# A change to a kernel

A Trainium2 kernel in raw Bass. Each change is traced through the code before it is run; then its result is given, and at the end why.

## The inputs

From the reference program:

~~~python
D_MODEL = 2048
BATCH = 1
SEQ = 256
DEPTH = 1
DEC_BATCH = 8
DEC_SEQ = 1
PAST_LEN = 1024
PAGE_SIZE = 128
N_HEADS = 8
HEAD_DIM = 64
V_DIM = 2 * HEAD_DIM
ATTN_QK = N_HEADS * 2 * HEAD_DIM
ATTN_WIDTH = N_HEADS * V_DIM
D_CONV = 1024
CONV_WIDTH = 3
D_FF = 5632
ROPE_THETA = 500000.0
ROT_DIM = HEAD_DIM // 4
Q_BLOCK = 128
LN_EPS = 1e-5
NEG_INF = -1e30
DEEPNORM_ALPHA = (2.0 * DEPTH) ** 0.25
DEEPNORM_BETA = (8.0 * DEPTH) ** -0.25
SPLIT_SIZES = (ATTN_QK, ATTN_QK, ATTN_WIDTH, D_CONV, D_CONV, D_CONV, D_MODEL, D_MODEL)
SPLIT_OFFSETS = [int(o) for o in np.cumsum(SPLIT_SIZES)[:-1]]
D_IN = int(sum(SPLIT_SIZES))
kernel_name = 'hybrid_diffattn_shortconv_macaron_deepnorm_step'
_drawn_inputs = setup_inputs
def setup_inputs(seed: int = 0) -> dict:
    key = jax.random.key(seed)
    ks = jax.random.split(key, 24)
    n_pages = PAST_LEN // PAGE_SIZE
    n_used = DEC_BATCH * n_pages
    n_pool = n_used + (n_used + 3) // 4
    def nrm(k, shape, scale):
        return jax.random.normal(k, shape, jnp.float32) * scale
    return {
        'x_prompt': nrm(ks[0], (BATCH, SEQ, D_MODEL), 1.0),
        'x_sample': nrm(ks[1], (DEC_BATCH, DEC_SEQ, D_MODEL), 1.0),
        'cache_k': nrm(ks[2], (DEPTH, n_pool, PAGE_SIZE, N_HEADS, V_DIM), 1.0),
        'cache_v': nrm(ks[3], (DEPTH, n_pool, PAGE_SIZE, N_HEADS, V_DIM), 1.0),
        'state_conv': nrm(ks[4], (DEPTH, DEC_BATCH, CONV_WIDTH - 1, D_CONV), 1.0),
        'page_table': jax.random.permutation(ks[5], n_pool)[:n_used].reshape(DEC_BATCH, n_pages).astype(jnp.int32),
        'ln_g': 1.0 + nrm(ks[6], (DEPTH, 3, D_MODEL), 0.02),
        'ln_b': nrm(ks[7], (DEPTH, 3, D_MODEL), 0.02),
        'ffn1_w_gate': nrm(ks[8], (DEPTH, D_MODEL, D_FF), D_MODEL ** -0.5),
        'ffn1_w_up': nrm(ks[9], (DEPTH, D_MODEL, D_FF), D_MODEL ** -0.5),
        'ffn1_w_down': nrm(ks[10], (DEPTH, D_FF, D_MODEL), D_FF ** -0.5 * DEEPNORM_BETA),
        'w_in': nrm(ks[11], (DEPTH, D_MODEL, D_IN), D_MODEL ** -0.5),
        'conv_w': nrm(ks[12], (DEPTH, CONV_WIDTH, D_CONV), CONV_WIDTH ** -0.5),
        'lambda_q1': nrm(ks[13], (DEPTH, HEAD_DIM), 0.1),
        'lambda_k1': nrm(ks[14], (DEPTH, HEAD_DIM), 0.1),
        'lambda_q2': nrm(ks[15], (DEPTH, HEAD_DIM), 0.1),
        'lambda_k2': nrm(ks[16], (DEPTH, HEAD_DIM), 0.1),
        'subln_g': 1.0 + nrm(ks[17], (DEPTH, V_DIM), 0.02),
        'w_attn_out': nrm(ks[18], (DEPTH, ATTN_WIDTH, D_MODEL), ATTN_WIDTH ** -0.5 * DEEPNORM_BETA),
        'w_conv_out': nrm(ks[19], (DEPTH, D_CONV, D_MODEL), D_CONV ** -0.5 * DEEPNORM_BETA),
        'w_o': nrm(ks[20], (DEPTH, D_MODEL, D_MODEL), D_MODEL ** -0.5 * DEEPNORM_BETA),
        'ffn2_w_gate': nrm(ks[21], (DEPTH, D_MODEL, D_FF), D_MODEL ** -0.5),
        'ffn2_w_up': nrm(ks[22], (DEPTH, D_MODEL, D_FF), D_MODEL ** -0.5),
        'ffn2_w_down': nrm(ks[23], (DEPTH, D_FF, D_MODEL), D_FF ** -0.5 * DEEPNORM_BETA),
    }
def setup_inputs(seed=0):
    import zlib
    import numpy as np
    out = dict(_drawn_inputs(seed))
    spreads = {}
    factors = {'lambda_q1': 7.841, 'lambda_k1': 8.0, 'lambda_q2': 7.725, 'lambda_k2': 8.0, 'subln_g': 8.0}
    for name, (base, spread) in spreads.items():
        noise = np.random.default_rng([zlib.crc32(name.encode()), seed]).standard_normal(out[name].shape)
        drawn = base * np.exp(spread * noise) if base else spread * noise
        out[name] = __import__('jax').numpy.asarray(drawn.astype(out[name].dtype))
    for name, factor in factors.items():
        out[name] = (out[name] * factor).astype(out[name].dtype)
    return out
~~~

## The kernel

This version passes the check below. Parts that the changes do not touch are left out, as marked.

~~~python
import itertools
from contextlib import ExitStack, contextmanager
import numpy as np
import concourse.bass as bass
from concourse import mybir
ALU = mybir.AluOpType
ACT = mybir.ActivationFunctionType
F32 = mybir.dt.float32
F32R = mybir.dt.float32r
I32 = mybir.dt.int32
AX = mybir.AxisListType.X
P = 128
D = 2048
T = 256
B = 8
N = T + B
F = 5632
HEADS, HD, VD = 8, 64, 128
DC = 1024
PAGE, PAGES = 128, 8
DT, FT, AT = D // P, F // P, DC // P
KC, MC = 2, 4
RING = 4
LEAD = 3
WARM = 9
WC = MC * P
ALPHA = 2.0 ** 0.25
# ... lines 28 to 40 stand in the diff
NEG = -1e30
ROT = 8
SLOTS = PAGES + 1
PT = 2
PAGE_SLOTS = 9
SEQS = 4
GROUPS = B // SEQS
HEAD_STATS = 22
LATE = DT - MC
# ... lines 50 to 56 left out
    def add(self, by=1):
# ... lines 58 to 84 left out
def program(nc, a, out):
    with ExitStack() as ctx:
# ... lines 87 to 98 left out
        TILE = N * 4
# ... lines 100 to 117 left out
        y_norm = shifted("y_norm", [P, DT, N], F32, x_at + DT * TILE)
# ... lines 119 to 122 left out
        ident = at("ident", [P, P])
        ones = at("ones", [P, P])
# ... lines 125 to 135 left out
        shift = at("shift", [P, N])
        mean_at = top
        mean = at("mean", [P, N])
        mean_sq = at("mean_sq", [P, N])
        rstd = at("rstd", [P, N])
# ... lines 141 to 151 left out
        EVEN, ODD, EARLY = RAW + 6, LATE // 2 * (RAW + 6) + 40, 3328
        NEXT, LOW, PAIR = RAW + 62, 640, 1296
# ... lines 154 to 158 left out
        def raw_tile(t, lo, cols):
            if t < LATE:
                first = 2 * PAIR + EARLY * lo + ODD * (t % 2) + EVEN * (t // 2)
            else:
                pair, k = divmod(t - LATE, KC)
                first = PAIR * pair + LOW * lo + NEXT * k
            return raw[:, first:first + cols]
        def early_columns(lo):
            first = 2 * PAIR + EARLY * lo
# ... lines 168 to 239 left out
        ps = ctx.enter_context(nc.psum_tensor("ps", [P, 8, 512], F32))
# ... lines 241 to 265 left out
        dve_step = sem("dve_step")
# ... lines 267 to 275 left out
        ln_mean = sem("ln_mean")
        ln_mean_sq = sem("ln_mean_sq")
        ln_inverse = sem("ln_inverse")
        ln_spread = sem("ln_spread")
        ln_centred = sem("ln_centred")
        pe_centred = sem("pe_centred")
        ln_spread_copied = sem("ln_spread_copied")
# ... lines 283 to 286 left out
        y_from_act = sem("y_from_act")
        y_from_dve = sem("y_from_dve")
        y_from_pool = sem("y_from_pool")
        ln_mean_copied = sem("ln_mean_copied")
# ... lines 291 to 358 left out
        y_stored = sem("y_stored")
# ... lines 360 to 384 left out
        SOFTMAX = [K_MULT[PAGES_K // 2 - 1] + 2, K_MULT[-1] + 2]
# ... lines 386 to 410 left out
        def _(sp):
            n = Count()
            def chunk(w, k0, col):
                sp.wait_ge(w_lo_ready, n.add())
                s = (n.n - 1) % RING
                src = w[k0 * P:(k0 + KC) * P, bass.ds(col, WC)].rearrange("(k p) n -> p k n", p=P)
                sp.dma_start(w_raw[:, s], src).then_inc(w_landed[s], 16)
            def x_pair(i):
                two = slice(KC * i, KC * (i + 1))
                sp.dma_start(y_norm[:, two], a["x_t"][:, two]).then_inc(x_in[i], 16)
# ... lines 421 to 454 left out
            def out_proj(w, chunks):
                with loop(sp, OUT_PAIRS, (n, 2 * chunks)) as i:
                    out_pair(w, chunks, i)
            def page_numbers(order, first, count):
                return nc.values_load_multi_w_load_instructions(
                    page_ids[0:1, order, first:first + count], engines=[mybir.EngineType.SP],
                    min_val=0, max_val=a["cache_k"].shape[1] - 1)[1]
            def page(cache, number, i):
                slot = i % PAGE_SLOTS
                sp.dma_start(kv_ring[:, slot], cache[0, bass.ds(number, 1)].rearrange("a k h e -> (a k) (h e)")
                             ).then_inc(kv_landed[slot], 16)
            numbers = {}
            def pages(x):
                for i, (_, kind, n_) in enumerate(PAGE_ORDER):
                    if PAGE_LOAD[i] != x:
                        continue
                    if i == 0:
                        sp.wait_ge(page_ids_in, 32)
                        sp.wait_ge(ln_mean, 1)
# ... lines 474 to 476 left out
                    if i >= PAGE_SLOTS:
                        _, was, m = PAGE_ORDER[i - PAGE_SLOTS]
                        if was == "k":
                            sp.wait_ge(k_free, m + 1)
                        else:
                            sp.wait_ge(v_free, m // SEQS + 1)
# ... lines 483 to 487 left out
                    pages((p - 2) * K_CH + c)
            x = 0
            for _, _, w, col, chunks in PANELS:
                for c in range(chunks):
                    chunk(a[w][0], KC * c, col)
                    pages(x)
                    x += 1
# ... lines 495 to 511 stand in the diff
        def _(pool):
            nc.gpsimd.memset(ones[:], 1.0).then_inc(made, 1)
            nc.gpsimd.memset(ident[:], 0.0).then_inc(made, 1)
            nc.gpsimd.memset(eps[:, 0:1], LN_EPS / ALPHA ** 2).then_inc(made, 1)
            nc.gpsimd.memset(eps[:, 1:2], LN_EPS).then_inc(made, 1)
            nc.gpsimd.memset(pick[:], 0.0).then_inc(made, 1)
            pool.wait_ge(made, 5)
            nc.gpsimd.affine_select(out=ident[:], in_=ident[:], compare_op=ALU.not_equal, fill=1.0, base=0,
                                    pattern=[[-1, P]], channel_multiplier=1).then_inc(made, 1)
            for g in range(GROUPS):
                for part in range(2):
                    if part == 1:
                        pool.wait_ge(made, 7 + 2 * g)
                    nc.gpsimd.affine_select(out=pick[:, g], in_=pick[:, g], compare_op=ALU.not_equal, fill=1.0,
                                            base=-(2 * g + part) * HEADS, pattern=[[-1, HEADS], [-P // SEQS, SEQS]],
# ... lines 527 to 536 left out
            def query(b):
                pool.dma_start(q_bcast[:, b % SEQS], q_scratch[b:b + 1].broadcast_to([P, DC])
                               ).then_inc(qb_landed[b % SEQS], 16)
            def gather_rotated(z):
                for half, c in itertools.product(range(2), range(2)):
                    first = c * HD + half * ROT
                    pool.dma_start(rot[c * HD:(c + 1) * HD, half], z[first:first + ROT, :, 0:T]).then_inc(rot_in, 16)
            def put_back(k, z):
                pool.wait_ge(roped, k)
                for half, c in itertools.product(range(2), range(2)):
                    first = c * HD + half * ROT
                    pool.dma_start(z[first:first + ROT, :, 0:T], rot[c * HD:(c + 1) * HD, half]).then_inc(rot_back, 16)
# ... lines 549 to 567 left out
            pool.wait_ge(ln_mean_copied, 1)
            for i in POOL_CENTRES:
                two = y[:, KC * i:KC * (i + 1)]
                nc.gpsimd.tensor_tensor(two, two, mean[:].rearrange("p (a n) -> p a n", a=1).broadcast_to([P, KC, N]),
                                        ALU.add).then_inc(ln_centred, 1)
            for t in POOL_SHIFTS:
                pool.wait_ge(ln_scaled, (NORMS - 1) * DT + KC * (t // KC + 1))
                nc.gpsimd.tensor_scalar(y_norm[:, t], y_norm[:, t], ln_g[:, NORMS - 1, t:t + 1], ln_b[:, NORMS - 1, t:t + 1],
                                        ALU.mult, ALU.add).then_inc(y_from_pool, 1)
        @block.tensor
        def _(pe):
# ... lines 579 to 592 left out
            def panel_chunk(banks, hi, lo, c, chunks, ready=None, first_bank=None, last_bank=None, by_tile=True):
                pe.wait_ge(w_lo_ready, n.add() + RING)
                s = (n.n - 1) % RING
                if c == 0 and ready is not None:
                    for k in range(KC):
                        pe.wait_ge(*ready(k))
                        for m in range(MC):
                            if k == 0:
                                bank_free(banks, m, first_bank, last_bank)
                            mm = products(banks, s, m, k, hi, lo, k, False)
                    mm.then_inc(w_used, 1)
# ... lines 604 to 606 left out
                if c < chunks - 1 or not by_tile:
                    for k, m in itertools.product(range(KC), range(MC)):
# ... lines 609 to 611 left out
                        mm = products(banks, s, m, k, hi, lo, c * KC + k, last)
                        if last and m < MC - 1:
                            mm.then_inc(tile_done, 1)
                    mm.then_inc(w_used, 1)
                    return
                for m in range(MC):
                    for k in range(KC):
                        kt = c * KC + k
                        mm = products(banks, s, m, k, hi, lo, kt, kt == chunks * KC - 1)
                    mm.then_inc(w_used if m == MC - 1 else tile_done, 1)
# ... lines 622 to 628 left out
            def side_by_side(hi, lo, chunks, ready):
# ... lines 630 to 642 left out
                for k in range(KC):
                    for s in range(1 - k, 2):
# ... lines 645 to 649 left out
                        for m in range(MC):
                            if k == 0:
                                bank_free(s, m, None, None)
                            mm = products(s, s, m, k, hi, lo, k, False)
                        if k == KC - 1:
                            mm.then_inc(w_used, 1)
                n.add()
                pe.wait_ge(*ready(2 * KC - 1))
                for k in range(KC):
# ... lines 659 to 662 left out
                    for m in range(MC):
                        mm = products(0, 2, m, k, hi, lo, KC + k, False)
                mm.then_inc(w_used, 1)
# ... lines 666 to 669 left out
            def panel_by_tile(banks, hi, lo, chunks):
# ... lines 671 to 676 left out
                for m in range(MC):
                    for c, s in zip((chunks - 2, chunks - 1), slots):
                        for k in range(KC):
                            kt = c * KC + k
                            mm = products(banks, s, m, k, hi, lo, kt, kt == chunks * KC - 1)
                        if m == MC - 1:
                            mm.then_inc(w_used, 1)
                        elif c == chunks - 1:
                            mm.then_inc(tile_done, 1)
# ... lines 686 to 694 left out
            def first_panels(k):
                for banks, c in itertools.product(range(2), range(K_CH)):
# ... lines 697 to 701 left out
                    for m in range(MC):
# ... lines 703 to 705 left out
                        for kk in range(KC):
# ... lines 707 to 711 left out
                            mm = nc.tensor.matmul(acc, wl, hi, start=False, stop=(kt == DT - 1))
                        if m == MC - 1:
                            mm.then_inc(w_used, 1)
                        elif c == K_CH - 1:
                            mm.then_inc(tile_done, 1)
# ... lines 717 to 734 left out
            def all_features(bank, x, start, stop):
                return nc.tensor.matmul(ps[:, bank, 0:N], ones[:], x, start=start, stop=stop)
            def by_block(bank, x, start, stop):
                for j in range(BLOCKS):
                    mm = nc.tensor.matmul(ps[QUARTER * j:QUARTER * (j + 1), bank, 0:BLOCK], ones[:, 0:QUARTER],
                                          x[:, BLOCK * j:BLOCK * (j + 1)], start=start, stop=stop, skip_group_check=True)
                return mm
            def out_and_norm(k, hi, lo, chunks, ready=None):
# ... lines 743 to 756 left out
                by_block(2, y_norm[:, DT - 2], True, False)
                all_features(0, one_sum[:], True, False)
                pe.wait_ge(out_of[1], uses[1](MC))
                by_block(1, y[:, DT - 1], False, True).then_inc(ln_sums, 1)
                pe.wait_ge(ln_partial, 2 * k)
                by_block(2, sq_sum[:], False, False)
                pe.wait_ge(ln_squared, 7 * k)
                by_block(2, y_norm[:, DT - 1], False, True).then_inc(ln_sums, 1)
                all_features(0, y[:, DT - 1], False, True).then_inc(ln_mean, 1)
                def keep(i, a):
                    nc.tensor.matmul(ps[:, CENTRE_BANKS[i % 2][a], 0:N], ident[:], y[:, KC * PE_CENTRES[i] + a],
                                     start=True, stop=False)
                def less_mean(i):
# ... lines 770 to 786 stand in the diff
                    for a in range(KC):
                        keep(i, a)
                    less_mean(i)
            def to_tokens(z, j, bank):
                for t in range(AT):
                    mm = nc.tensor.transpose(ps[:, bank + t // 4, (t % 4) * P:(t % 4 + 1) * P],
                                             z[:, t, j * P:(j + 1) * P], ident[:])
                mm.then_inc(turned, 1)
            def to_rows():
                nc.tensor.transpose(ps[0:ROWS, 4, 0:P], s_cols[:], ident[:]).then_inc(turned, 1)
            one = nc.const_aps.tensor(1.0, [P, P], F32)
            for _ in range(WARM):
                nc.tensor.matmul(ps[:, 2 * MC - 1, 0:P], one, one, start=True, stop=True)
            pe.sem_inc(w_used, RING)
# ... lines 801 to 804 left out
            def prompt_scores(h):
# ... lines 806 to 810 left out
                if h > NORMED[0][-1]:
                    pe.wait_ge(o_turned, sum(h > heads[-1] for heads in NORMED))
                    pe.wait_ge(o_new_ready, sum(x + new < HEAD[h] for x, new in zip(SOFTMAX, NEW_TOKEN)))
                for c in range(2):
                    q, k = z_q[c * HD:(c + 1) * HD, h], z_k[c * HD:(c + 1) * HD, h]
                    nc.tensor.matmul(ps[:, 4 + c, 0:P], q[:, 0:P], k[:, 0:P], start=True, stop=True)
                    mm = nc.tensor.matmul(ps[:, 4 + c, P:3 * P], q[:, P:T], k[:, 0:T], start=True, stop=True)
                mm.then_inc(sc_done, 1)
            def turn_attention(h):
                pe.wait_ge(at_ready, h + 1)
                for b in range(3):
                    mm = nc.tensor.transpose(ps[:, 4, b * P:(b + 1) * P], attn[:, b], ident[:])
                mm.then_inc(at_turned, 1)
# ... lines 824 to 829 left out
            def turn_out(i):
                pe.wait_ge(o_normed, i + 1)
                for k in range(len(NORMED[i]) * PT):
                    mm = nc.tensor.transpose(ps[:, 4 + k // 4, (k % 4) * P:(k % 4 + 1) * P],
                                             o_tok[:, k // PT, k % PT], ident[:])
                mm.then_inc(o_kept, 1)
            def page_values(step):
# ... lines 837 to 842 left out
                for half in (1, 0) if step == 0 else (0, 1):
                    if step == 0 and half == 0:
                        pe.wait_ge(o_new_ready, 1)
                    for k in range(SEQS):
                        at_page = PAD * (1 - g) + (k * SLOTS + j) * 2 * HEADS
                        rows = slice(k * P // SEQS, (k + 1) * P // SEQS)
                        mm = nc.tensor.matmul(ps[rows, 6 + half], s_flat[:, at_page:at_page + P // SEQS],
                                              kv_ring[:, slots[k], half * WC:(half + 1) * WC],
                                              start=(j == 0), stop=(j == PAGES - 1), skip_group_check=True)
                mm.then_inc(v_free, 1)
            def middle(x):
# ... lines 854 to 858 left out
                if x == LAMBDA_SUM:
                    pe.wait_ge(lam_prod_ready, 2)
                    nc.tensor.matmul(ps[:, 7, 0:2], ones[0:HD, :], lam_prod[:], start=True, stop=True).then_inc(lam_sum, 1)
# ... lines 862 to 879 left out
                for g in range(GROUPS):
                    turn, sums = SOFTMAX_BANKS[g]
                    if x == SOFTMAX[g] - 1:
# ... lines 883 to 885 left out
                        nc.tensor.transpose(ps[0:64, turn, 0:P], s_max[:], ident[:]).then_inc(ss_turned, 1)
                    if x == SOFTMAX[g] + 1:
                        pe.wait_ge(ss_diag, g + 1)
                        nc.tensor.matmul(ps[:, turn, 0:64], ones[0:64], s_diag[:], start=True, stop=True).then_inc(ss_bcast, 1)
                    if x == SOFTMAX[g] + 7:
                        pe.wait_ge(ss_sums, g + 1)
                        nc.tensor.matmul(ps[:, sums, 0:64], ones[:], s_max[:], start=True, stop=True).then_inc(ss_den, 1)
# ... lines 893 to 905 left out
                if x == BY_HEAD:
                    pe.wait_ge(sums_ready, 1)
                    for h in range(HEADS):
                        at_col = (h % MC) * (P - 1)
                        mm = nc.tensor.transpose(ps[:, 6 + h // MC, at_col:at_col + P], s_sums[:, h * VD:(h + 1) * VD], ident[:])
                    mm.then_inc(by_head, 1)
                if x == BY_HEAD + 3:
                    pe.wait_ge(os_square, 1)
                    nc.tensor.matmul(ps[:, 7, 0:B * HEADS], ones[:], o_sqs[:], start=True, stop=True).then_inc(os_sumsq, 1)
# ... lines 915 to 927 left out
        def _(sc):
# ... lines 929 to 948 left out
            def first_chunks():
                sc.wait_ge(x_in_first, 16)
                nc.scalar.activation(x_hi[:, 0], y_norm[:, 0], ACT.Copy).then_inc(x_hi_first, 1)
                for s in range(2):
                    sc.wait_ge(w_landed_first[s], 16)
                    nc.scalar.activation(w_hi[:, s, 0], w_raw[:, s, 0], ACT.Copy).then_inc(first_hi, 1)
                for s in range(2):
                    sc.wait_ge(w_landed[s], at_.landed[s].add(16))
                    n.add()
                    nc.scalar.activation(w_hi[:, s, 1], w_raw[:, s, 1], ACT.Copy).then_inc(w_hi_ready, 1)
                    if s == 0:
                        sc.wait_ge(x_in[0], 16)
                        nc.scalar.activation(x_hi[:, 1], y_norm[:, 1], ACT.Copy).then_inc(x_hi_ready, 1)
            def third_chunk():
                sc.wait_ge(w_landed_third, 16)
                nc.scalar.activation(w_hi[:, 2, 0], w_raw[:, 2, 0], ACT.Copy).then_inc(third_hi, 1)
                sc.wait_ge(w_landed[2], at_.landed[2].add(16))
                n.add()
                nc.scalar.activation(w_hi[:, 2, 1], w_raw[:, 2, 1], ACT.Copy).then_inc(w_hi_ready, 1)
            def hi_pair(k, i):
                if k == 0:
                    two = slice(KC * i, KC * (i + 1))
                    sc.wait_ge(x_in[i], 16)
                    nc.scalar.activation(x_hi[:, two], y_norm[:, two], ACT.Copy).then_inc(x_hi_ready, 1)
                    return
                for t in range(KC * i, KC * (i + 1)):
                    sc.wait_ge(ln_scaled, (k - 1) * DT + t + 1)
# ... lines 976 to 1000 left out
            def h_high(i, done):
                sc.wait_ge(*done)
                nc.scalar.activation(h_hi[:, bass.ds(i * MC, MC)], hid[:], ACT.Copy).then_inc(h_hi_ready, 1)
# ... lines 1004 to 1025 left out
            def square(tiles):
                nc.scalar.activation(y_norm[:, tiles], y[:, tiles], ACT.Square).then_inc(ln_squared, 1)
            def out_and_norm(k, chunks):
# ... lines 1029 to 1032 left out
                if k < NORMS:
                    nc.scalar.activation(early_columns(0), early_gb(k), ACT.Copy).then_inc(raw_hi_ready, 1)
# ... lines 1035 to 1042 left out
                square(slice(2 * MC, 3 * MC))
# ... lines 1044 to 1049 left out
                for m in range(MC):
                    sc.wait_ge(out_of[1], out_n[1](m + 1 - MC))
                    square(slice(DT - MC + m, DT - MC + m + 1))
                if k < NORMS:
                    split_hi(1)
                    nc.scalar.activation(late_columns(0), late_gb(k), ACT.Copy).then_inc(raw_hi_ready, 1)
                    raw_tiles(k, range(LATE, DT))
                    split_hi(1)
                    sc.wait_ge(ln_mean, k)
                    nc.scalar.activation(mean_sq[:], mean[:], ACT.Square).then_inc(ln_mean_sq, 1)
                    split_hi(1)
                    sc.wait_ge(ln_var, k)
                    nc.scalar.activation(rstd[:], sq_sum[:], ACT.Sqrt, bias=eps[:, 0:1]).then_inc(ln_std, 1)
# ... lines 1063 to 1071 left out
                                first_panel_out(0, ACT.Silu, first_gu[:, 0])
                            split_hi(1)
                    split_hi(1)
                    return
                sc.wait_ge(ln_sums, 2 * k - 1)
                by_row = slice(0, BLOCKS * QUARTER)
                nc.scalar.activation(mean_sq[by_row, 0:BLOCK], ps[by_row, 1, 0:BLOCK], ACT.Square, scale=1.0 / D).then_inc(ln_mean_sq, 1)
                sc.wait_ge(ln_var, k)
# ... lines 1080 to 1096 stand in the diff
                nc.scalar.activation(dst, ps[:, bank:bank + 2].rearrange("p b n -> p (b n)"), ACT.Copy).then_inc(tok_ready, 1)
            def sample_rows(dst):
                k = tokens.n = tokens.n + 1
                sc.wait_ge(turned, k)
                nc.scalar.activation(dst, ps[0:ROWS, 4, 0:P], ACT.Copy).then_inc(tok_ready, 1)
            tokens.n = 0
            for k in range(KC):
                sc.dma_start(y_norm[:, k], a["x_t"][:, k]).then_inc(x_in_first if k == 0 else x_in[0], 16)
# ... lines 1105 to 1111 left out
            def prompt_exp(h):
                sc.wait_ge(sc_max, h + 1)
                for part in range(2):
                    for c in range(2):
                        blocks = prob[:, c, 0:1] if part == 0 else prob[:, c, 1:3]
                        i = 2 * part + c
                        nc.scalar.activation(blocks, blocks, ACT.Exp, bias=stats[:, h, 4 + i:5 + i],
                                             accum_out=stats[:, h, 8 + i:9 + i]).then_inc(sc_exp, 1)
            def attention_turned(h):
                sc.wait_ge(at_turned, h + 1)
                nc.scalar.activation(attn_t[:], ps[:, 4, 0:3 * P].rearrange("p (b q) -> p b q", b=3),
                                     ACT.Copy).then_inc(att_ready, 1)
            def prompt_out(h):
# ... lines 1125 to 1128 left out
                for part in range(2):
                    o = ps[:, 5, part * VD:(part + 1) * VD]
                    first = stats[:, h, 12 + 2 * part:13 + 2 * part]
                    nc.scalar.activation(o_tok[:, h - NORMED[i][0], part], o, ACT.Copy, scale=first)
                    nc.scalar.activation(o, o, ACT.Square, scale=first,
                                         accum_out=stats[:, h, 18 + part:19 + part]).then_inc(o_ready, 1)
# ... lines 1135 to 1153 left out
            def sample_columns(z):
                nc.scalar.activation(s_cols[:].rearrange("p (b t) -> p t b", t=AT), z[:, :, T:N], ACT.Copy).then_inc(cols_ready, 1)
# ... lines 1156 to 1158 left out
            for x in range(LEAD, MIDDLE + LEAD):
# ... lines 1160 to 1180 left out
                if x == K_TURN + LEAD + 6:
                    sc.wait_ge(s_roped, 2)
                    sc.dma_start(out["k_sample"].rearrange("b (t d) -> (b t) d", d=P), qk_s[:]).then_inc(k_sample_stored, 16)
                if x == LATE_STORES:
                    sc.wait_ge(rot_back, 2 * ROT_BACK)
                    sc.dma_start(out["k_prompt_t"].rearrange("(t p) n -> p t n", p=P), z_k[:, :, 0:T]).then_inc(k_prompt_stored, 16)
                if x == LATE_STORES + 3:
                    sc.wait_ge(tok_ready, 4)
                    sc.dma_start(out["v_prompt"].rearrange("(j p) e -> p j e", p=P), v_tok[:]).then_inc(kv_stored, 16)
                if x == V_TURN + LEAD + 1:
                    tokens(v_tok[:, 0], 4)
                    tokens(v_tok[:, 1], 6)
                    nc.scalar.activation(v_new[:], z_v[:, :, T:N], ACT.Copy).then_inc(v_new_ready, 1)
                if x == V_TURN + LEAD + 2:
                    sc.wait_ge(v_new_ready, 1)
                    sc.dma_start(out["v_sample_t"], v_new[:]).then_inc(kv_stored, 16)
# ... lines 1197 to 1202 left out
                for i, heads in enumerate(NORMED):
# ... lines 1204 to 1207 left out
                    if x == NORM[i] + LEAD + 2:
                        sc.wait_ge(o_kept, i + 1)
                        nc.scalar.activation(
                            o_all[:, heads[0]:heads[-1] + 1, 0:T],
                            ps[:, 4:6].rearrange("p b n -> p (b n)")[:, 0:len(heads) * T].rearrange("p (h n) -> p h n", n=T),
                            ACT.Copy, scale=subln[:]).then_inc(o_turned, 1)
# ... lines 1214 to 1218 left out
                if x == SOFTMAX[1] + 12:
                    sc.wait_ge(ss_attn, 2)
                    sc.wait_ge(v_free, PAGES)
                    nc.scalar.activation(s_rows, s_attn(1), ACT.Copy).then_inc(ss_kept, 1)
# ... lines 1223 to 1269 left out
        def _(v):
# ... lines 1271 to 1275 left out
            def then(ins):
                ins.then_inc(dve_step, 1)
                v.wait_ge(dve_step, own.add())
# ... lines 1279 to 1293 left out
            def residual(t0, shifted=False):
                part = y[:, bass.ds(t0, MC)]
# ... lines 1296 to 1307 left out
            def over_tiles(x, tiles):
                return x.rearrange("p (a n) -> p a n", a=1).broadcast_to([P, tiles, N])
# ... lines 1310 to 1315 left out
            def centre(i):
                two = y[:, KC * i:KC * (i + 1)]
# ... lines 1318 to 1342 left out
            def lo_pair(k, i):
                if k == 0:
                    two = slice(KC * i, KC * (i + 1))
# ... lines 1346 to 1374 left out
            def norm_and_apply(k, chunks, factor):
# ... lines 1376 to 1380 left out
                sum_four(sq_sum, y_norm, 3 * MC).then_inc(ln_partial, 1)
                split_lo(2)
                v.wait_ge(ln_sums, 2 * k)
                V.tensor_scalar(mean[:], ps[:, MC, 0:N], 1.0 / D, None, ALU.mult).then_inc(ln_mean, 1)
# ... lines 1385 to 1391 left out
                v.wait_ge(ln_mean, k)
# ... lines 1393 to 1410 left out
            def first_panel_out(banks, dst):
# ... lines 1412 to 1417 left out
                V.tensor_tensor(dst, acc[:, :, 0:N], over_tiles(rstd[:], MC), ALU.mult).then_inc(out_of[banks], MC)
# ... lines 1419 to 1423 left out
            def out_and_norm(k, chunks, factor):
# ... lines 1425 to 1430 left out
                sum_four(one_sum, y, 0, first=True).then_inc(ln_first, 1)
# ... lines 1432 to 1434 left out
                V.tensor_tensor(y[:, 0:MC], y[:, 0:MC], over_tiles(shift[:], MC), ALU.subtract).then_inc(ln_shifted, 1)
# ... lines 1436 to 1447 left out
                for p in range(1, 3):
# ... lines 1449 to 1452 left out
                    then(sum_four(one_sum, y, MC * p))
# ... lines 1454 to 1457 left out
                    then(sum_four(sq_sum, y_norm, MC * p))
# ... lines 1459 to 1466 left out
                def add_squares(m, signal=None):
                    v.wait_ge(ln_squared, 7 * k - 3 + m)
                    ins = V.tensor_tensor(sq_sum[:], sq_sum[:], y_norm[:, DT - MC + m], ALU.add)
                    if signal is None:
                        then(ins)
                    else:
                        ins.then_inc(signal, 1)
                def add_sums(m):
# ... lines 1475 to 1478 left out
                    ins = V.tensor_tensor(one_sum[:], one_sum[:], y[:, DT - MC + m], ALU.add)
                    if m < MC - 2:
                        then(ins)
                    else:
                        ins.then_inc(ln_partial, 1)
                    if m == 1:
                        add_squares(0)
                residual_panel(1, chunks, 3 * MC, factor, after=add_sums)
                v.wait_ge(ln_sums, 2 * k)
                v.wait_ge(ln_mean_sq, k)
                by_row = slice(0, BLOCKS * QUARTER)
                V.scalar_tensor_tensor(sq_sum[by_row, 0:BLOCK], ps[by_row, 2, 0:BLOCK], 1.0 / D, mean_sq[by_row, 0:BLOCK],
# ... lines 1491 to 1500 stand in the diff
                        v.wait_ge(ln_centred, POOL_CENTRES.index(i) + 1)
                    elif i in PE_CENTRES:
                        j = PE_CENTRES.index(i)
                        v.wait_ge(pe_centred, j + 1)
                        first, second = CENTRE_BANKS[j % 2]
                        v.wait_ge(ln_spread_copied, 1)
                        centred = ps[:, first:second + 1:second - first, 0:N]
                        inverse = shift[:].rearrange("p (j n) -> p j n", n=BLOCK)
                    V.tensor_tensor(y_norm[:, two].rearrange("p a (j n) -> p a j n", n=BLOCK),
                                    centred.rearrange("p a (j n) -> p a j n", n=BLOCK),
                                    inverse.rearrange("p (a j) n -> p a j n", a=1).broadcast_to([P, KC, BLOCKS, BLOCK]),
                                    ALU.mult).then_inc(ln_scaled, KC)
                v.wait_ge(ln_scaled, k * DT)
                for t in DVE_SHIFTS:
                    V.tensor_scalar(y_norm[:, t], y_norm[:, t], ln_g[:, k - 1, t:t + 1], ln_b[:, k - 1, t:t + 1],
                                    ALU.mult, ALU.add).then_inc(y_from_dve, 1)
# ... lines 1517 to 1589 left out
            def rope_prompt():
                for f in range(2):
                    ins = V.tensor_tensor(rot_t[:, f], rot[:], rot_cs[:, f].rearrange("p (a n) -> p a n", a=1)
# ... lines 1593 to 1617 left out
            def prompt_attn(h):
# ... lines 1619 to 1625 left out
                for i, b in ((0, slice(0, 1)), (1, slice(1, 3))):
                    ins = V.scalar_tensor_tensor(attn[:, b].rearrange("p b k -> p (b k)"),
# ... lines 1628 to 1631 left out
            def head_norm(i):
                heads = slice(NORMED[i][0], NORMED[i][-1] + 1)
                v.wait_ge(o_std, i + 1)
                rstd = stats[:, heads, 20:22]
# ... lines 1636 to 1656 left out
            def softmax(x, g):
                first = SOFTMAX[g]
# ... lines 1659 to 1695 left out
            def conv(x):
                taps = [conv_state[:, :, :, 0], conv_state[:, :, :, 1], u[:, :, T:N]]
                for half in range(2):
# ... lines 1699 to 1708 left out
                    for back in (1, 2):
                        if x == CONV + 5 + 4 * back + 2 * half:
                            for t in range(MC * half, MC * (half + 1)):
                                ins = V.scalar_tensor_tensor(conv_o[:, t, back:T], u[:, t, 0:T - back], conv_w[:, 2 - back, t:t + 1],
# ... lines 1713 to 1721 left out
                if x == CONV + 2:
                    V.tensor_copy(conv_new[:, :, :, 0], conv_state[:, :, :, 1]).then_inc(conv_new_ready, 1)
                    V.tensor_copy(conv_new[:, :, :, 1], u[:, :, T:N]).then_inc(conv_new_ready, 1)
                    for j in range(3):
                        ins = V.tensor_tensor(conv_t[:, j], taps[j],
# ... lines 1727 to 1742 left out
            for x in range(LEAD, MIDDLE + LEAD):
# ... lines 1744 to 1797 left out
                if x == BY_HEAD + LEAD + 1:
                    v.wait_ge(by_head, 1)
                    v.wait_ge(o_new_ready, 2)
                    for four in range(2):
                        heads = slice(MC * four, MC * (four + 1))
                        sums = ps[:, 6 + four].rearrange("p (h k g x s) -> p x s h g k", h=MC, k=SEQS, g=GROUPS, x=2)[:, 0, MC * four]
                        o = o_all[:, heads, T:N].rearrange("p h (g k) -> p h g k", k=SEQS)
                        ins = V.tensor_tensor(o, sums, o_new[:, heads].rearrange("p h (g k) -> p h g k", k=SEQS), ALU.add)
                    ins.then_inc(seqs_out, 1)
                if x == BY_HEAD + 8:
                    v.wait_ge(os_std, 1)
                    then(V.reciprocal(o_sqs[:], o_sqs[:]))
                    V.scalar_tensor_tensor(o_all[:, :, T:N], o_all[:, :, T:N], subln[:],
                                           o_sqs[:].rearrange("p (h b) -> p h b", b=B), ALU.mult, ALU.mult).then_inc(o_scaled, 1)
# ... lines 1812 to 1830 left out
                    V.tensor_tensor(m_lo[:, four], sig_conv[:, four], m_hi[:, four].bitcast(F32), ALU.subtract).then_inc(m_ready, 1)
            out_and_norm(2, K_CH, 1.0 / ALPHA)
            ffn(2, norm=3)
def rope_tables():
    inv = np.power(np.float32(500000.0), -np.arange(0, 2 * ROT, 2, dtype=np.float32) / np.float32(2 * ROT))
    ang = (np.arange(PAGE * PAGES + 1, dtype=np.float32)[:, None] * inv.astype(np.float32)).astype(np.float32)
    both = np.stack([np.cos(ang), np.sin(ang)]).astype(np.float32)
    prompt = np.broadcast_to(both[:, :T].transpose(2, 0, 1)[None, :, None], (2, ROT, HEADS, 2, T)).reshape(P, 2, T)
# ... lines 1839 to 1845 stand in the diff
    from concourse.bass_utils import run_bass_kernel_spmd
    x = {k: np.asarray(v) for k, v in inputs.items()}
    feats = lambda v, t: v.reshape(-1, t, P).transpose(2, 0, 1)
    arrays = {k: x[k] for k in _PLAIN}
    arrays |= {
        "x_t": np.concatenate([x["x_prompt"][0], x["x_sample"][:, 0]]).T.reshape(DT, P, N).transpose(1, 0, 2),
        "page_table": x["page_table"].reshape(1, -1),
        "page_table_by_step": x["page_table"].reshape(B // SEQS, SEQS, PAGES).transpose(0, 2, 1).reshape(1, -1),
        "ln_g": feats(x["ln_g"], DT), "ln_b": feats(x["ln_b"], DT), "conv_w": feats(x["conv_w"], AT),
        "state_conv": x["state_conv"][0].reshape(B, 2, AT, P).transpose(3, 2, 0, 1),
        "rope_prompt": rope_tables()[0], "rope_sample": rope_tables()[1],
        "subln_g": x["subln_g"].reshape(P, 1),
        "lambdas": np.concatenate([x["lambda_" + k] for k in ("q1", "k1", "q2", "k2")]).T,
    }
    nc = bacc.Bacc("TRN2", target_bir_lowering=False, num_devices=1)
    feed, args, outs = {}, {}, {}
    for name, v in arrays.items():
        v = np.ascontiguousarray(v)
        feed["in_" + name] = v
        args[name] = nc.dram_tensor("in_" + name, v.shape, mybir.dt.from_np(v.dtype), kind="ExternalInput").ap()
    for name, shape in _OUTS.items():
        outs[name] = nc.dram_tensor("out_" + name, shape, F32, kind="ExternalOutput").ap()
# ... lines 1868 to 1874 stand in the diff
            r["conv_prompt_t"].transpose(2, 1, 0).reshape(1, 1, 2, DC),
            r["k_sample"].reshape(1, B, 1, *heads), r["v_sample_t"].transpose(2, 1, 0).reshape(1, B, 1, *heads),
            r["conv_sample_t"].transpose(2, 3, 1, 0).reshape(1, B, 2, DC))
~~~

## The check

Each version is built for the chip and then run in the instruction-level simulator with its race detector on. The run must end, and the outputs must be finite and agree with the reference within bounds. A version can fail by a data race, a semaphore race, a deadlock, NaN or inf, wrong values, a read of memory that it has not written, or a refusal by the build. The simulator fills memory that was never written with NaN and refuses most reads of bytes that still belong to an earlier tile.

## Change 1, to the kernel above

~~~diff
--- before.py
+++ after.py
@@ -28,13 +28,14 @@
 LN_EPS = 1e-5
 NORMS = 3
 PAIRS = DT // KC
-POOL_CENTRES = (1, 3, 5, 7)
-PE_CENTRES = (2, 4, 6)
-CENTRE_BANKS = (0, 4), (6, 7)
+POOL_CENTRES = (1, 3, 5)
+PE_CENTRES = (2, 4, 7)
+DVE_CENTRES = (0, 6)
+CENTRE_BANKS = (4, 5), (6, 7)
 BLOCKS, BLOCK, QUARTER = 3, 88, 32
-ACT_SHIFTS = (0, 1, 2, 3, 4, 5, 6, 7, 10, 11, 12)
-POOL_SHIFTS = (8, 9, 13)
-DVE_SHIFTS = (14, 15)
+ACT_SHIFTS = (0, 1, 2, 3, 4, 5, 6, 8, 10, 12)
+POOL_SHIFTS = (7, 9, 11, 13, 14)
+DVE_SHIFTS = (15,)
 ROWS = B * AT
 LAMBDA_INIT = 0.8 - 0.6
 SCALE = HD ** -0.5
@@ -495,17 +496,15 @@
             out_proj(a["w_attn_out"][0], A_CH)
             out_proj(a["w_o"][0], K_CH)
             ffn(a["ffn2_w_gate"][0], a["ffn2_w_up"][0], a["ffn2_w_down"][0])
-            y_out = out["y_t"].rearrange("(t p) n -> p t n", p=P)
-            for i in range(PAIRS - 2):
-                two = slice(KC * i, KC * (i + 1))
-                if KC * i in POOL_SHIFTS:
-                    sp.wait_ge(y_from_pool, POOL_SHIFTS.index(KC * i) + KC)
-                else:
-                    sp.wait_ge(y_from_act, ACT_SHIFTS.index(KC * i) + KC)
-                sp.dma_start(y_out[:, two], y_norm[:, two]).then_inc(y_stored, 16)
-            sp.wait_ge(y_from_dve, len(DVE_SHIFTS))
-            sp.dma_start(y_out[:, DT - KC:DT], y_norm[:, DT - KC:DT]).then_inc(y_stored, 16)
-            sp.wait_ge(y_stored, 16 * PAIRS)
+            y_out = out["y_t"]
+            stores = [slice(0, 1), slice(1, KC)] + [slice(KC * i, KC * (i + 1)) for i in range(1, PAIRS - 1)]
+            for part in stores:
+                sp.wait_ge(y_from_act, sum(t < part.stop for t in ACT_SHIFTS))
+                from_pool = sum(t < part.stop for t in POOL_SHIFTS)
+                if from_pool > 0:
+                    sp.wait_ge(y_from_pool, from_pool)
+                sp.dma_start(y_out[:, part], y_norm[:, part]).then_inc(y_stored, 16)
+            sp.wait_ge(y_stored, 16 * (len(stores) + 1))
             sp.wait_ge(kv_stored, 16 * 2)
             sp.wait_ge(conv_stored, 16 * 2)
         @block.gpsimd
@@ -770,17 +769,15 @@
                     for a in range(KC):
                         mm = nc.tensor.matmul(ps[:, CENTRE_BANKS[i % 2][a], 0:N], ident[:], mean[:], start=False, stop=True)
                     mm.then_inc(pe_centred, 1)
-                keep(0, 1)
+                for a in range(KC):
+                    keep(0, a)
                 pe.wait_ge(ln_inverse, 1)
-                for first in (1, 1 + MC):
-                    for j in range(BLOCKS):
-                        row = slice(QUARTER * j, QUARTER * j + 1)
-                        mm = nc.tensor.matmul(ps[:, first + j, 0:BLOCK], ones[row], rstd[row, 0:BLOCK], start=True, stop=True)
-                    mm.then_inc(ln_spread, 1)
+                for j in range(BLOCKS):
+                    row = slice(QUARTER * j, QUARTER * j + 1)
+                    mm = nc.tensor.matmul(ps[:, 1 + j, 0:BLOCK], ones[row], rstd[row, 0:BLOCK], start=True, stop=True)
+                mm.then_inc(ln_spread, 1)
                 pe.wait_ge(ln_mean_copied, 1)
-                keep(0, 0)
                 less_mean(0)
-                pe.wait_ge(ln_spread_copied, 1)
                 for i in range(1, len(PE_CENTRES)):
                     if i >= 2:
                         pe.wait_ge(ln_scaled, (NORMS - 1) * DT + KC * (PE_CENTRES[i - 2] + 1))
@@ -1080,17 +1077,17 @@
                 nc.scalar.activation(rstd[by_row, 0:BLOCK], sq_sum[by_row, 0:BLOCK], ACT.Sqrt, bias=eps[by_row, 0:1]).then_inc(ln_std, 1)
                 sc.wait_ge(ln_mean, k)
                 nc.scalar.activation(mean[:], ps[:, 0, 0:N], ACT.Copy, scale=-1.0 / D).then_inc(ln_mean_copied, 1)
-                sc.wait_ge(ln_spread, 2)
-                nc.scalar.activation(shift[:].rearrange("p (j n) -> p j n", n=BLOCK), ps[:, 1 + MC:2 * MC, 0:BLOCK], ACT.Copy
+                sc.wait_ge(ln_spread, 1)
+                nc.scalar.activation(shift[:].rearrange("p (j n) -> p j n", n=BLOCK), ps[:, 1:1 + BLOCKS, 0:BLOCK], ACT.Copy
                                      ).then_inc(ln_spread_copied, 1)
                 for t in ACT_SHIFTS:
                     sc.wait_ge(ln_scaled, (k - 1) * DT + KC * (t // KC + 1))
                     nc.scalar.activation(y_norm[:, t], y_norm[:, t], ACT.Identity, bias=ln_b[:, k - 1, t:t + 1],
                                          scale=ln_g[:, k - 1, t:t + 1]).then_inc(y_from_act, 1)
-                two = slice(DT - 2 * KC, DT - KC)
-                sc.wait_ge(y_from_act, len(ACT_SHIFTS))
+                two = slice(DT - KC, DT)
                 sc.wait_ge(y_from_pool, len(POOL_SHIFTS))
-                sc.dma_start(out["y_t"].rearrange("(t p) n -> p t n", p=P)[:, two], y_norm[:, two]).then_inc(y_stored, 16)
+                sc.wait_ge(y_from_dve, len(DVE_SHIFTS))
+                sc.dma_start(out["y_t"][:, two], y_norm[:, two]).then_inc(y_stored, 16)
             def tokens(dst, bank):
                 k = tokens.n = tokens.n + 1
                 sc.wait_ge(turned, k)
@@ -1491,10 +1488,15 @@
                                        ALU.mult, ALU.subtract).then_inc(ln_var, 1)
                 v.wait_ge(ln_std, k)
                 V.reciprocal(rstd[by_row, 0:BLOCK], rstd[by_row, 0:BLOCK]).then_inc(ln_inverse, 1)
-                v.wait_ge(ln_mean_copied, 1)
-                then(V.tensor_tensor(y[:, 0:KC], y[:, 0:KC], over_tiles(mean[:], KC), ALU.add))
+                v.wait_ge(ln_mean, k)
+                def less_mean(i):
+                    two = y[:, KC * i:KC * (i + 1)]
+                    then(V.scalar_tensor_tensor(two, over_tiles(ps[:, 0, 0:N], KC), -1.0 / D, two, ALU.mult, ALU.add))
+                less_mean(DVE_CENTRES[0])
                 v.wait_ge(ln_spread, 1)
                 for i in range(PAIRS):
+                    if i == DVE_CENTRES[1] - 1:
+                        less_mean(i + 1)
                     two = slice(KC * i, KC * (i + 1))
                     centred, inverse = y[:, two], ps[:, 1:1 + BLOCKS, 0:BLOCK]
                     if i in POOL_CENTRES:
@@ -1839,7 +1841,7 @@
     return prompt, np.broadcast_to(both[:, -1], (ROWS, 2, ROT))
 _PLAIN = ["cache_k", "cache_v", "ffn1_w_gate", "ffn1_w_up", "ffn1_w_down", "w_in", "w_attn_out", "w_conv_out",
           "w_o", "ffn2_w_gate", "ffn2_w_up", "ffn2_w_down"]
-_OUTS = {"y_t": (D, N), "k_prompt_t": (DC, T), "v_prompt": (T, DC), "k_sample": (B, DC), "v_sample_t": (P, AT, B),
+_OUTS = {"y_t": (P, DT, N), "k_prompt_t": (DC, T), "v_prompt": (T, DC), "k_sample": (B, DC), "v_sample_t": (P, AT, B),
          "conv_prompt_t": (P, AT, 2), "conv_sample_t": (P, AT, B, 2)}
 def kernel(**inputs):
     import concourse.bacc as bacc
@@ -1868,7 +1870,7 @@
     program(nc, args, outs)
     r = run_bass_kernel_spmd(nc, [feed], core_ids=[0]).results[0]
     r = {k: r["out_" + k] for k in _OUTS}
-    yt = r["y_t"].T
+    yt = r["y_t"].transpose(2, 1, 0).reshape(N, D)
     heads = (HEADS, VD)
     return (yt[:T].reshape(1, T, D), yt[T:].reshape(B, 1, D),
             r["k_prompt_t"].T.reshape(1, 1, T, *heads), r["v_prompt"].reshape(1, 1, T, *heads),
~~~

### Trace

1. The hunks in order.
   - Constants: centring is Pool pairs 1, 3, 5; PE pairs 2, 4, 7; DVE pairs 0, 6. `CENTRE_BANKS` becomes (4,5), (6,7). The three shift lists change.
   - SP tail: new `stores` list, waits on `y_from_act` and `y_from_pool`, and a new `y_stored` total.
   - PE tail: both tiles of `keep(0, a)` now stand before `ln_inverse`, one spread into banks 1 to 3 remains, and the `ln_spread_copied` wait goes.
   - ACT tail: `shift` is copied from banks 1 to 3 after `ln_spread` 1, and its DMA now takes tiles 14 and 15.
   - DVE tail: `less_mean` reads PSUM bank 0, for pair 0 and, at i = 5, for pair 6.
   - Host: `y_t` becomes (P, DT, N), with a matching transpose.

2. Centring coverage. D = 2048 gives DT = 16 and PAIRS = 8. The lists give {1,3,5}, {2,4,7}, {0,6}: each pair 0 to 7 once. In the DVE loop, `i == DVE_CENTRES[1] - 1` is i = 5, so tiles 12 and 13 are centred one trip before they are scaled. `then` waits for completion on `dve_step`, so the next trip reads finished data. Pool pair 5 waits `ln_centred` 3, and Pool makes exactly three increments.

3. PE bank reuse. `keep(0, a)` writes banks 4 and 5 while earlier panel results may have been there. The line `pe.wait_ge(out_of[1], uses[1](MC))` precedes it and covers all four evacuations of the second bank set. `keep(1)` writes banks 6 and 7. The removed `ln_spread_copied` wait protected ACT's read of banks 5 to 7; ACT now reads 1 to 3, so it has nothing left to protect there. `keep(2)` reuses 4 and 5 after `ln_scaled` reaches 32 + 2*(2+1) = 38, which means DVE has scaled pair 2. The last trip, pair 7, waits `pe_centred` 3.

4. Does the spread overwrite unread data in banks 1 to 3? ACT's `mean_sq` read of bank 1 signals `ln_mean_sq`. DVE waits on it, reads bank 2, signals `ln_var`, and the chain through `ln_std` and the reciprocal ends in `ln_inverse`, which PE awaits. The partial groups opened in banks 4 and 5 lie in other banks, so the spread's start flags clear none of their bits. After the spread nothing printed writes banks 1 to 3 in this tail, so dropping the second spread leaves no later writer to race.

5. DVE `less_mean(0)`. Who wrote bank 0? The last `all_features(0, ..., True).then_inc(ln_mean, 1)`; `v.wait_ge(ln_mean, k)` covers it. The expression is ps * (-1/D) + y, the same value as adding the negated mean. One tensor input is in PSUM and one in SBUF, which is legal for VectorE. The new CENTRE_BANKS no longer includes bank 0, so PE writes nothing there afterwards; `less_mean(6)` at i = 5 still sees the sum.

6. Does writing y pair 0 or 6 race older readers? PE's sums over y precede the matmul that signals `ln_mean`, and the Trainium skill on TensorE states that matmuls complete in program order. ACT's squares are covered because PE awaited `ln_squared` 7k before signalling. Pool touches tiles 2, 3, 6, 7, 10, 11, and PE reads 4, 5, 8, 9, 14, 15; none is 0, 1, 12 or 13.

7. Can two engines meet in one bank? ACT's `nc.scalar.activation(mean[:], ps[:, 0, 0:N], ...)` and DVE's read of `ps[:, 0, 0:N]` both wait only on `ln_mean`, once ACT has issued the Sqrt and DVE the reciprocal. Nothing orders them. Likewise ACT's copy of banks 1 to 3 and DVE's pair 0 scaling both follow `ln_spread` 1. The replaced code kept these reads apart with a second spread. The PSUM page of the Trainium skill says two engines reading one bank and quadrant can collide on silicon, reads against reads included. So these are real hardware hazards. Whether the simulator's detector counts two reads is not shown; neither access changes bytes, so no data ordering between them is required.

8. DVE operands in the loop. Pairs 0, 1, 3, 5, 6 take `centred` from SBUF and `inverse` from PSUM. Pairs 2, 4, 7 take `centred` from PSUM and `inverse` from `shift` after `ln_spread_copied` 1. The slice is 4:6:1 or 6:8:1, so two banks each time. No instruction has two PSUM tensor inputs. The copy into `shift` has shape [P, 3, 88] on both sides, 264 columns.

9. Shifts. ACT has 0 to 6, 8, 10, 12, ten tiles; Pool has 7, 9, 11, 13, 14; DVE has 15; sixteen distinct tiles. Pool's first shift waits `ln_scaled` 40, its last 48. DVE shifts only after 48. None of these holds up a centring that DVE awaits: Pool issues all its centres before its first shift.

10. Stores. SP slices are 0:1, 1:2, 2:4, up to 12:14, eight of them. First trip: `y_from_act` 1. For 6:8: act 7 (tiles 0 to 6), pool 1 (tile 7). Last, 12:14: act 10, pool 4 (7, 9, 11, 13). Each list is in tile order, so each count names the right tiles. ACT's DMA of 14:16 waits pool 5 and DVE 1. The total is 8 + 1 = 9 stores, and the wait is 16*9; only the full sum is awaited, so shared increments are harmless.

11. Host layout. Device bytes are [p, t, n]; `transpose(2, 1, 0)` gives [n, t, p], and the reshape gives feature t*128 + p, matching `x_t`. DMA slices have shape [128, tiles, 264] on both sides.

12. Weighing. Coverage, counts, bank reuse, values and layout close. The riskiest new access is the unordered pair of PSUM reads in step 7. `ln_mean` and `ln_spread` order both readers after the writes, and no later write reaches those banks, so no conflicting update exists. The forecast is a pass, with a PSUM bank conflict as the clear alternative if the detector treats simultaneous reads as the hardware does.

Verdict before the run: it passes the check (chance of passing: 62 in 100).

### Result

The version failed with a data race.

~~~text
PsumBankConflict: PSUM bank conflict (core 0): DVE READ(ps) and the earlier Activation READ(ps) both use PSUM bank 0, partitions 0-31, and nothing orders them: the earlier instruction is Activation instruction #1165 and engine DVE is only synchronized with Activation instructions through #1164.
Prior Instruction I-18696 : ACT Activation wait:S[ln_mean]>=3 out=[dt.float32@mean_71_set:[[264, 128], [1, 264]]] in=[dt.float32@ps_set:[[4096, 128], [1, 264]], 0, -0.00048828125, 0] func=ActivationFunctionType.Copy  update:S[ln_mean_copied]++1
Current Instruction I-21284 : DVE TensorScalarPtr wait:S[ln_mean]>=3 out=[dt.float32@y_54_set+4:[[4228, 128], [1, 528]]] in=[dt.float32@ps_set:[[4096, 128], [0, 2], [1, 264]], -0.00048828125, dt.float32@y_54_set+4:[[4228, 128], [1, 528]]] op0=AluOpType.mult reverse0=False op1=AluOpType.add reverse1=False apply_transpose=False is_tensor_scalar_addr=False is_scalar_tensor_tensor=True is_tensor_tensor_scan=False negate_second_output=False  update:S[dve_step]++1
~~~

## Trying a fix

Step 7 found this: Activation #1165 (I-18696) copies `mean` from bank 0 while DVE I-21284, synchronized only through #1164, reads it for `less_mean(0)`. DVE must await `ln_mean_copied`; step 7's second pair, on banks 1 to 3, likewise needs DVE to await `ln_spread_copied`.

~~~diff
--- before.py
+++ after.py
@@ -1489,10 +1489,10 @@
                 v.wait_ge(ln_std, k)
                 V.reciprocal(rstd[by_row, 0:BLOCK], rstd[by_row, 0:BLOCK]).then_inc(ln_inverse, 1)
-                v.wait_ge(ln_mean, k)
+                v.wait_ge(ln_mean_copied, 1)
                 def less_mean(i):
                     two = y[:, KC * i:KC * (i + 1)]
                     then(V.scalar_tensor_tensor(two, over_tiles(ps[:, 0, 0:N], KC), -1.0 / D, two, ALU.mult, ALU.add))
                 less_mean(DVE_CENTRES[0])
-                v.wait_ge(ln_spread, 1)
+                v.wait_ge(ln_spread_copied, 1)
                 for i in range(PAIRS):
                     if i == DVE_CENTRES[1] - 1:
~~~

Each new wait follows the completion of ACT's only read of the contested banks, and ACT itself awaited the PE writes, so DVE inherits that order too. Neither wait closes a cycle: ACT needs `ln_mean`, and `ln_spread` needs only `ln_inverse`, which DVE issues earlier. PE writes neither bank 0 nor banks 1 to 3 afterwards. The remaining risk is a second fault hidden behind the first, in the stores or the regrouped centring; their counts close, so a pass is likely. Chance of passing: 90 in 100.

The patched version passed the check.

The run confirms the patched version as a whole, which was not run on a chip. The first wait cures the reported conflict. No run tested the second wait alone. DVE's centring of pair 0 gives up its overlap with ACT's copy of bank 0, and its first scaling with the copy of banks 1 to 3. The forecast's "ACT's only read of the contested banks" is false: ACT also reads bank 1 for `mean_sq`, which `ln_mean_sq` already orders.

## Why change 1 failed

The deciding rule is in the message and in the Trainium skill's PSUM page: two engines may not use one bank and quadrant at once, reads against reads included. That page measured wrong read data and status 1004, so a chip is exposed whenever the reads overlap.

Before the change, DVE centred pair 0 from SBUF `mean[:]`, and the second spread gave ACT banks 5 to 7 to copy.

The trace in hindsight. Step 7 found both pairs, wrote "Nothing orders them" and cited the rule; step 12 then let them go because "no conflicting update exists". Step 7's own close, "no data ordering between them is required", fails in the same way: two reads were enough for the check. `v.wait_ge(ln_mean, k)` beside `sc.wait_ge(ln_mean, k)` settled it before the run.

Step 7 is also loose in saying that the second spread kept "these reads" apart. That holds for banks 1 to 3. For bank 0 the replaced code had DVE read SBUF `mean[:]`.

For what follows the spread, step 4 looked only for a later writer of banks 1 to 3, and step 5 closed bank 0 with the producer's semaphore and the lack of a later write; neither asks about a second reader. The pair in banks 1 to 3 is a hazard by the same rule. The patched version orders it with `ln_spread_copied`, though no message named it.

To carry over. When an operand moves from an SBUF copy to the PSUM bank it was copied from, or two engines' private PSUM copies are merged, check that any two uses of that bank and quadrant by different engines are ordered, reads against reads included. A shared wait on the producer does not order the readers.
